# A change to a kernel

A Trainium2 kernel in Tile. Each change is traced through the code before it is run; then its result is given, and at the end why.

## The inputs

From the reference program:

~~~python
D_MODEL = 1024
BATCH = 1
SEQ = 1024
DEPTH = 2
DEC_BATCH = 8
DEC_SEQ = 1
PAST_LEN = 8192
PAGE_SIZE = 128
N_EVEN = (DEPTH + 1) // 2
N_ODD = DEPTH // 2
EPS = 1e-6
A_WIDTH = D_MODEL
A_HEAD_DIM = 64
A_HEADS = A_WIDTH // A_HEAD_DIM
A_GROUPS = 2
A_STATE = 128
A_CONV = 4
A_CONV_DIM = A_WIDTH + 2 * A_GROUPS * A_STATE
SSD_CHUNK = 128
B_WIDTH = D_MODEL
B_CHUNK = 128
B_GROUPS = B_WIDTH // 128
C_WIDTH = D_MODEL
C_CONV = 31
D_WIDTH = D_MODEL
D_HEADS = 16
D_BLOCK = D_WIDTH // D_HEADS
D_CONV = 4
LRU_C = 8.0
EVEN_IN = 2 * A_WIDTH + 2 * A_GROUPS * A_STATE + A_HEADS + 3 * B_WIDTH
EVEN_MIX = A_WIDTH + B_WIDTH
EVEN_SPLITS = [A_WIDTH, A_WIDTH + A_CONV_DIM, A_WIDTH + A_CONV_DIM + A_HEADS,
               A_WIDTH + A_CONV_DIM + A_HEADS + B_WIDTH,
               A_WIDTH + A_CONV_DIM + A_HEADS + 2 * B_WIDTH]
ODD_IN = 3 * C_WIDTH + 2 * D_WIDTH
ODD_MIX = C_WIDTH + D_WIDTH
ODD_SPLITS = [C_WIDTH, 2 * C_WIDTH, 3 * C_WIDTH, 3 * C_WIDTH + D_WIDTH]
~~~

The reference program's inputs, by name, type and shape:

~~~text
x_prompt: float32 [1, 1024, 1024]
x_sample: float32 [8, 1, 1024]
state_ssm: float32 [1, 8, 16, 64, 128]
state_ssd_conv: float32 [1, 8, 3, 1536]
state_ccv: float32 [1, 8, 30, 1024]
state_lru_conv: float32 [1, 8, 3, 1024]
state_lru: float32 [1, 8, 1024]
norm_even: float32 [1, 1024]
w_in_even: float32 [1, 1024, 5648]
ssd_conv_w: float32 [1, 4, 1536]
ssd_conv_b: float32 [1, 1536]
ssd_dt_bias: float32 [1, 16]
ssd_a_log: float32 [1, 16]
ssd_d: float32 [1, 16]
ssd_norm: float32 [1, 1024]
gmlp_ln_g: float32 [1, 1024]
gmlp_ln_b: float32 [1, 1024]
gmlp_w_s: float32 [1, 8, 128, 128]
gmlp_b_s: float32 [1, 8, 128]
w_out_even: float32 [1, 2048, 1024]
norm_odd: float32 [1, 1024]
w_in_odd: float32 [1, 1024, 5120]
ccv_w: float32 [1, 31, 1024]
ccv_b: float32 [1, 1024]
ccv_ln_g: float32 [1, 1024]
ccv_ln_b: float32 [1, 1024]
lru_conv_w: float32 [1, 4, 1024]
lru_conv_b: float32 [1, 1024]
lru_wa: float32 [1, 16, 64, 64]
lru_ba: float32 [1, 1024]
lru_wx: float32 [1, 16, 64, 64]
lru_bx: float32 [1, 1024]
lru_lambda: float32 [1, 1024]
w_out_odd: float32 [1, 2048, 1024]
final_norm: float32 [1024]
~~~

## The kernel

This version passes the check below. Parts that the changes do not touch are left out, as marked.

~~~python
from contextlib import ExitStack
import concourse.bass as bass
import concourse.tile as tile
from concourse import mybir
from concourse._compat import with_exitstack
from concourse.masks import make_identity
F32 = mybir.dt.float32
F32R = mybir.dt.float32r
AF = mybir.ActivationFunctionType
OP = mybir.AluOpType
P = 128
L = 1024
NS = 8
NT = L + NS
CH = NT // 3
NB = 8
NC = 8
EPS = 1e-6
WPRI = 700
NTAG = {"xy": 8, "bc": 4, "S": 1, "xx": 2, "ce": 1, "cb": 2, "ld": 2, "ws": 2, "mt": 4}
RELU_ACT = 4
CPRI = 4000
PROW = {}
# ... lines 24 to 27 left out
    PROW[_n] = _r
    _r += _k
PR_ALL = _r
PROW["bc_w"] = _r
PROW["bc_b"] = _r + 4
PR_BC = _r + 5
S_SSD, S_LRUC, S_LRU, S_BC = 0, 24, 48, 56
SR_ALL, SR_BC = 56, 80
@with_exitstack
def tile_trunk(ctx, tc, a, o):
    nc = tc.nc
    V, S, T, G, SY = nc.vector, nc.scalar, nc.tensor, nc.gpsimd, nc.sync
    cp = ctx.enter_context(tc.tile_pool(name="cp", bufs=1))
    wp = ctx.enter_context(tc.tile_pool(name="wp", bufs=2))
    hp = ctx.enter_context(tc.tile_pool(name="hp", bufs=1))
    sp = ctx.enter_context(tc.tile_pool(name="sp", bufs=2))
    pp = ctx.enter_context(tc.tile_pool(name="pp", bufs=1, space=bass.MemoryType.PSUM))
    dp = ctx.enter_context(tc.tile_pool(name="dp", bufs=1, space=bass.MemoryType.DRAM))
    def blk(tag, name, shape=None, dt=F32):
        return hp.tile(shape or [P, NT], dt, name=name, tag=tag, bufs=NTAG[tag])
    def bank(tag, name):
        return pp.tile([P, 512], F32, name=name, tag=tag, bufs=4 if tag == "mm" else 2)
    def dram(name, shape):
        return dp.tile(shape, F32, name=name, tag=name, bufs=1)
    def rowt(name):
        return sp.tile([38, P], F32, name=name, tag="rows", bufs=3)
    def rowb(src, off, n, parts=P):
        return bass.AP(tensor=src.tensor, offset=src.offset + off, ap=[[0, parts], [1, n]])
    def tok(c):
        return (P, c * P) if c < 8 else (NS, L)
    ident = cp.tile([P, P], F32, name="ident")
    make_identity(nc, ident)
    tri = cp.tile([P, P], F32, name="tri")
    one1 = cp.tile([P, 1], F32, name="one1")
# ... lines 62 to 65 left out
    epsc = cp.tile([P, 1], F32, name="epsc")
    V.memset(epsc, EPS)
    hnh = cp.tile([P, NB, NT], F32R, name="hnh")
    hnl = cp.tile([P, NB, NT], F32R, name="hnl")
    hn = [(hnh[:, k, :], hnl[:, k, :]) for k in range(NB)]
    def load_w(src, name):
        n = src.shape[1]
        with tc.high_priority(WPRI):
            raw = wp.tile([P, NB, n], F32, name="wr_" + name, tag="wr")
            SY.dma_start(raw, src.rearrange("(k p) c -> p k c", p=P))
            wh = wp.tile([P, NB, n], F32R, name="wh_" + name, tag="wh")
            S.copy(wh, raw)
            wl = wp.tile([P, NB, n], F32R, name="wl_" + name, tag="wl")
            V.tensor_sub(wl, raw, wh.bitcast(F32))
        return wh, wl
    def chunk(w, xs, c, name, evac, k0=0):
        wh, wl = w
        ps = bank("mm", f"mm_{name}_{c}")
        cs = slice(c * CH, (c + 1) * CH)
        for i in range(NB):
            k = (i + k0) % NB
            xh, xl = xs[k]
            T.matmul(ps[:, :CH], wh[:, k, :], xh[:, cs], start=i == 0, stop=False)
            T.matmul(ps[:, :CH], wh[:, k, :], xl[:, cs], start=False, stop=False)
            T.matmul(ps[:, :CH], wl[:, k, :], xh[:, cs], start=False, stop=i == NB - 1)
        evac(ps[:, :CH], cs)
    def unit(src, xs, name, evac, k0=0):
        w = load_w(src, name)
        for c in range(3):
            chunk(w, xs, c, name, evac, k0)
    def split(src, h, l):
        S.copy(h, src)
        V.tensor_sub(l, src, h.bitcast(F32))
    def act_evac(dst, func, **kw):
        def f(ps, cs):
            S.activation(dst[:, cs], ps, func, **kw)
        return f
    def copy_evac(dst):
        def f(ps, cs):
            S.copy(dst[:, cs], ps)
        return f
    def rstd_bcast(s, n, name):
        ps = bank("sA", "nst_" + name)
        for c in range(9):
            lo = c * P if c < 8 else NT - P
            T.matmul(ps[:, c:c + 1], s[:, lo:lo + P], one1, start=True, stop=True)
        st = sp.tile([P, 9], F32, name="st_" + name, tag="nst")
        S.activation(st, ps[:, :9], AF.Sqrt, bias=epsc, scale=1.0 / n)
        V.reciprocal(st, st)
        R = blk("mt", "R_" + name)
        for q in range(3):
            ps = bank("sA", f"nb_{name}{q}")
            for c in range(q * 4, min(9, q * 4 + 4)):
                i0 = 0 if c < 8 else P - NS
                T.matmul(ps[:, (c % 4) * P:(c % 4) * P + P - i0], st[:, c:c + 1].to_broadcast([P, P]), ident[:, i0:],
                         start=True, stop=True)
            n = 512 if q < 2 else NS
            S.copy(R[:, q * 512:q * 512 + n], ps[:, :n])
        return R
    x_p, x_s = a["x_prompt"][0], a["x_sample"].rearrange("b t d -> (b t) d")
    w_in_e, w_out_e = a["w_in_even"][0], a["w_out_even"][0]
    w_in_o, w_out_o = a["w_in_odd"][0], a["w_out_odd"][0]
    ZC, XC, DTC, UC, VC, GC = 0, 1024, 2560, 2576, 3600, 4624
    GAC, GBC, GCC, XDC, GDC = 0, 1024, 2048, 3072, 4096
    xts = []
    for c in range(9):
        n = P if c < 8 else NS
        xt = blk("xy" if c < 8 else "ws", f"xt{c}", [P, L])
        SY.dma_start(xt[:n], x_p[c * P:(c + 1) * P] if c < 8 else x_s)
        xts.append(xt)
    gb = blk("ws", "gb", [P, L])
    S.dma_start(gb, rowb(a["norm_even"], 0, L))
    for c in range(9):
        n = P if c < 8 else NS
        xt = xts[c]
        xn = blk("mt", f"xn{c}", [P, L])
        st = sp.tile([P, 1], F32, name=f"xst{c}", tag="xst")
# ... lines 143 to 155 left out
    pc = cp.tile([P, NB, PR_BC], F32, name="pc")
    sc = cp.tile([P, NB, SR_BC], F32, name="sc")
    def pcol(name, j, k=0):
        return pc[:, j, PROW[name] + k:PROW[name] + k + 1]
    def load_params():
        pr = blk("bc", "pr", [P, L])
        for name, r in PROW.items():
            if name in ("bc_w", "bc_b", "ssd_d", "ssd_a_log"):
                continue
            src = a[name]
            if name == "ssd_conv_w":
                S.dma_start(pr[r:r + 4], src[0, :, :L])
                S.dma_start(pr[PROW["bc_w"]:PROW["bc_w"] + 4, :512], src[0, :, L:])
            elif name == "ssd_conv_b":
                S.dma_start(pr[r:r + 1], src[:, :L])
                S.dma_start(pr[PROW["bc_b"]:PROW["bc_b"] + 1, :512], src[:, L:])
            elif len(src.shape) == 3:
                S.dma_start(pr[r:r + src.shape[1]], src[0])
            else:
                S.dma_start(pr[r:r + 1], src)
        hrow = sp.tile([2, 16], F32, name="hrow", bufs=1)
        S.dma_start(hrow[0:1], a["ssd_d"])
        S.dma_start(hrow[1:2], a["ssd_a_log"])
        hexp = blk("bc", "hexp", [2, 16, 64])
        V.tensor_copy(hexp, hrow[:, :, None].to_broadcast([2, 16, 64]))
        S.dma_start(pr[PROW["ssd_d"]:PROW["ssd_d"] + 2], hexp.rearrange("p h e -> p (h e)"))
        sr = blk("bc", "sr", [P, L])
        ssc = a["state_ssd_conv"][0].rearrange("b k c -> (b k) c")
        S.dma_start(sr[S_SSD:S_SSD + 24], ssc[:, :L])
        S.dma_start(sr[S_LRUC:S_LRUC + 24], a["state_lru_conv"][0].rearrange("b k c -> (b k) c"))
        S.dma_start(sr[S_LRU:S_LRU + 8], a["state_lru"][0])
        S.dma_start(sr[S_BC:S_BC + 24, :512], ssc[:, L:])
        for t, dst, rb, ra in ((pr, pc, PR_BC, PR_ALL), (sr, sc, SR_BC, SR_ALL)):
            for q in range(2):
                R = rb if q == 0 else ra
                ps = bank("sA", f"pct{rb}{q}")
                for i in range(4):
                    j = q * 4 + i
                    T.transpose(ps[:, i * P:i * P + R], t[:R, j * P:(j + 1) * P], ident[:R, :R])
                V.tensor_copy(dst[:, q * 4:q * 4 + 4, :R], ps.rearrange("p (i t) -> p i t", i=4)[:, :, :R])
    load_params()
    res0 = dram("res0", [NB, P, NT])
    def keep_x():
        for c in range(9):
            n = P if c < 8 else NS
            xo = blk("ld", f"xo{c}", [P, NB, P])
            for q in range(2):
                ps = bank("sB", f"xT{c}{q}")
                for i in range(4):
                    j = q * 4 + i
                    T.transpose(ps[:, i * P:i * P + n], xts[c][:n, j * P:(j + 1) * P], ident[:n, :n])
                S.copy(xo[:, q * 4:q * 4 + 4, :n], ps.rearrange("p (i t) -> p i t", i=4)[:, :, :n])
            SY.dma_start(res0[:, :, c * P:c * P + n].rearrange("j p t -> p j t"), xo[:, :, :n])
    def tail_rows(t, lo, n, name, *outs):
        ps = bank("sA", "tl_" + name)
        T.transpose(ps[:n, :P], t[:, lo:lo + n], ident)
        rows = rowt("rows_" + name)
        S.copy(rows[:n], ps[:n, :P])
        i = 0
        for dst in outs:
            m = dst.shape[0]
            SY.dma_start(dst, rows[i:i + m])
            i += m
    def conv4(rw, dst, w, bcol, srow, j):
        pw, pb = PROW[w], PROW[bcol]
        col = lambda k: pc[:, j, pw + k:pw + k + 1]
        S.activation(dst, rw, AF.Identity, bias=pc[:, j, pb:pb + 1], scale=col(3))
        for k in range(3):
            d = 3 - k
            V.scalar_tensor_tensor(dst[:, d:L], rw[:, :L - d], col(k), dst[:, d:L], op0=OP.mult, op1=OP.add)
        st = sc[:, j, srow:srow + 24].rearrange("p (b k) -> p k b", k=3)
        for k in range(3):
            V.scalar_tensor_tensor(dst[:, L:], st[:, k, :], col(k), dst[:, L:], op0=OP.mult, op1=OP.add)
    def x_post(rw, col, j, bc, dst, name):
        conv4(rw, dst, "bc_w" if bc else "ssd_conv_w", "bc_b" if bc else "ssd_conv_b", S_BC if bc else S_SSD, j)
        S.activation(dst, dst, AF.Silu)
        tail_rows(rw, L - 3, 11, name, o["ssd_conv_prompt"][0, 0, :, col:col + P], o["ssd_conv_sample"][0, :, 2, col:col + P])
    def x_unit(col, j, bc, dst, name):
        rw = blk("mt", f"rw_{name}")
        unit(w_in_e[:, XC + col:XC + col + P], hn, name, copy_evac(rw))
        x_post(rw, col, j, bc, dst, name)
    Bm, Cm, xy = [None, None], [None, None], [None] * 8
    bcs = dram("bcs", [4, NS, P])
    def b_unit(g):
        Bm[g] = blk("bc", f"B{g}")
        x_unit(1024 + g * P, g, True, Bm[g], f"B{g}")
    def c_unit(g):
        Cm[g] = blk("bc", f"C{g}")
        x_unit(1280 + g * P, 2 + g, True, Cm[g], f"C{g}")
    def bc_rows(g):
        ps = bank("sA", f"bcs{g}")
        T.transpose(ps[:NS, :P], Bm[g][:, L:], ident)
        T.transpose(ps[:NS, P:2 * P], Cm[g][:, L:], ident)
        for i in range(2):
            t = rowt(f"bcr{g}{i}")
            S.copy(t[:NS], ps[:NS, i * P:(i + 1) * P])
            SY.dma_start(bcs[2 * g + i], t[:NS])
    def xj(j):
        xy[j] = blk("xy", f"x{j}")
        x_unit(j * P, j, False, xy[j], f"x{j}")
    Bm[0], Cm[0] = blk("bc", "B0"), blk("bc", "C0")
    rws = [blk("mt", "rw_B0"), blk("mt", "rw_C0")]
    ws = [load_w(w_in_e[:, XC + 1024:XC + 1152], "B0"), load_w(w_in_e[:, XC + 1280:XC + 1408], "C0")]
    for c in range(3):
# ... lines 260 to 263 left out
    dt = cp.tile([P, 144], F32, name="dt")
    dA = cp.tile([P, 128], F32, name="dA")
    csv = cp.tile([P, 128], F32, name="csv")
    dec = cp.tile([P, 128], F32, name="dec")
    dtot = cp.tile([P, 128], F32, name="dtot")
    sel = cp.tile([32, 16], F32, name="sel")
    dtb = cp.tile([P, 16], F32, name="dtb")
    ea = cp.tile([P, 16], F32, name="ea")
    csd = dram("csd", [8, 16, P])
    def softplus(dst, t, n, name):
        tm = blk("ld", "spt_" + name, [P, 4, n])
        e, s, s2, p = (tm[:, i, :] for i in range(4))
        V.scalar_tensor_tensor(e, t, -1.0, t, op0=OP.mult, op1=OP.max)
        S.activation(e, e, AF.Exp, scale=-1.0)
        V.tensor_scalar(s, e, 2.0, None, op0=OP.add)
# ... lines 279 to 284 left out
        V.scalar_tensor_tensor(p, p, 1.0, s, op0=OP.add, op1=OP.mult)
        V.tensor_scalar(e, t, 0.0, None, op0=OP.max)
        V.scalar_tensor_tensor(dst, p, 2.0, e, op0=OP.mult, op1=OP.add)
    def dt_unit():
        draw = blk("mt", "draw", [32, NT])
        with tc.high_priority(WPRI):
            raw = wp.tile([P, NB, 16], F32, name="wr_dt", tag="wr")
            SY.dma_start(raw, w_in_e[:, DTC:DTC + 16].rearrange("(k p) c -> p k c", p=P))
            whl = wp.tile([P, NB, 32], F32R, name="wh_dt", tag="wh")
            S.copy(whl[:, :, :16], raw)
            V.tensor_sub(whl[:, :, 16:], raw, whl[:, :, :16].bitcast(F32))
        for c in range(3):
            ps = bank("mm", f"mm_dt{c}")
            cs = slice(c * CH, (c + 1) * CH)
            for k, (xh, xl) in enumerate(hn):
                T.matmul(ps[:32, :CH], whl[:, k, :], xh[:, cs], start=k == 0, stop=False)
                T.matmul(ps[:16, :CH], whl[:, k, :16], xl[:, cs], start=False, stop=k == NB - 1)
            S.copy(draw[:, cs], ps[:32, :CH])
        V.tensor_add(sel, ident[:32, :16], ident[:32, 16:32])
        S.dma_start(dtb, rowb(a["ssd_dt_bias"], 0, 16))
        S.dma_start(ea, rowb(a["ssd_a_log"], 0, 16))
        S.activation(ea, ea, AF.Exp)
        ps = bank("sA", "dtT")
        T.matmul(ps[:, 128:144], draw[:, :P], sel, start=True, stop=True)
        for c in range(9):
            n, lo = tok(c)
            T.matmul(ps[:n, c * 16:(c + 1) * 16], draw[:, lo:lo + n], sel, start=True, stop=True)
        dtr = blk("ld", "dtr", [P, 144])
        V.tensor_add(dtr.rearrange("p (c h) -> p c h", h=16), ps[:, :144].rearrange("p (c h) -> p c h", h=16),
                     dtb[:, None, :].to_broadcast([P, 9, 16]))
        softplus(dt, dtr, 144, "dt")
        V.scalar_tensor_tensor(dA.rearrange("p (c h) -> p c h", h=16), dt[:, :128].rearrange("p (c h) -> p c h", h=16),
                               -1.0, ea[:, None, :].to_broadcast([P, 8, 16]), op0=OP.mult, op1=OP.mult)
        ps = bank("sA", "cs")
        T.matmul(ps[:, :128], tri, dA, start=True, stop=True)
        T.matmul(ps[:, 128:256], ones, dA, start=True, stop=True)
        V.tensor_copy(csv, ps[:, :128])
        V.tensor_sub(dec, ps[:, 128:256], csv)
        S.activation(dec, dec, AF.Exp)
        S.activation(dtot, ps[:, 128:256], AF.Exp)
        csT = blk("ld", "csT", [16, 8, P])
        for q in range(2):
            ps = bank("sA", f"csT{q}")
            for i in range(4):
                c = q * 4 + i
                T.matmul(ps[:16, i * P:(i + 1) * P], dA[:, c * 16:(c + 1) * 16], tri, start=True, stop=True)
            S.copy(csT[:, q * 4:q * 4 + 4, :], ps[:16].rearrange("p (i t) -> p i t", i=4))
        SY.dma_start(csd.rearrange("c h l -> h c l"), csT)
    st2 = blk("S", "st2", [P, 2, 512])
    def ssd_group(g):
        h0 = g * 8
        st = st2[:, g, :]
        for c in range(NC):
# ... lines 338 to 351 left out
            bt = sp.tile([P, P], F32, name="bt" + tg, tag="bt")
            S.copy(bt, pb[:, :P])
            cbm = sp.tile([P, P], F32, name="cbm" + tg, tag="cbm")
# ... lines 355 to 378 left out
                V.scalar_tensor_tensor(xy[j][:, cs], xy[j][:, cs], pcol("ssd_d", j), py[:, i * P:(i + 1) * P],
                                       op0=OP.mult, op1=OP.add)
# ... lines 381 to 395 left out
    dtc = cp.tile([P, NB, NS], F32, name="dtc")
    dAc = cp.tile([P, NB, NS], F32, name="dAc")
    def sample_dt():
        ps = bank("sA", "dtc")
        dx = blk("ld", "dx", [NS, 16, 64])
        V.tensor_copy(dx, dt[:NS, 128:144, None].to_broadcast([NS, 16, 64]))
        dx = dx.rearrange("p h e -> p (h e)")
        for j in range(NB):
            T.matmul(ps[:, j * NS:(j + 1) * NS], dx[:, j * P:(j + 1) * P], ident[:NS, :NS], start=True, stop=True)
        V.tensor_copy(dtc, ps[:, :64].rearrange("p (j b) -> p j b", j=NB))
        eac = sp.tile([P, NB], F32, name="eac", bufs=1)
        S.activation(eac, pc[:, :, PROW["ssd_a_log"]], AF.Exp)
        V.scalar_tensor_tensor(dAc, dtc, -1.0, eac[:, :, None].to_broadcast([P, NB, NS]), op0=OP.mult, op1=OP.mult)
        S.activation(dAc, dAc, AF.Exp)
    def ssd_sample(g):
        bb = blk("xx", f"bb{g}", [P, NS, P])
        SY.dma_start(bb, rowb(bcs, 2 * g * NS * P, NS * P).rearrange("p (b n) -> p b n", b=NS))
        cb = blk("xx", f"cbb{g}", [P, NS, P])
        SY.dma_start(cb, rowb(bcs, (2 * g + 1) * NS * P, NS * P).rearrange("p (b n) -> p b n", b=NS))
        for i in range(4):
# ... lines 416 to 418 left out
            xd = sp.tile([P, 2, NS], F32, name=f"xds{j}", tag="xds")
# ... lines 420 to 427 left out
            V.scalar_tensor_tensor(xy[j][:, L:], xy[j][:, L:], pcol("ssd_d", j), xd[:, 1], op0=OP.mult, op1=OP.add)
# ... lines 429 to 432 left out
    mv = cp.tile([P, NB, 2], F32, name="mv")
    vsT = cp.tile([P, NB, NS], F32, name="vsT")
# ... lines 435 to 447 left out
        ps = bank("sA", f"vTs{j}")
# ... lines 449 to 452 left out
    def v_norm():
        for c in range(8):
            V.bn_aggr(mv[:, c, :], bst[:, c].rearrange("p j s -> p (j s)"))
        S.activation(mv[:, :, 1], mv[:, :, 1], AF.Sqrt, bias=epsc)
        V.reciprocal(mv[:, :, 1], mv[:, :, 1])
        vs = blk("mt", "vs", [NS, L])
        SY.dma_start(vs, vsd)
        b2 = sp.tile([NS, 2, 6], F32, name="vsb", bufs=1)
        for q in range(2):
            V.bn_stats(b2[:, q, :], vs[:, q * 512:(q + 1) * 512])
        m2 = sp.tile([NS, 2], F32, name="vsm", bufs=1)
        V.bn_aggr(m2, b2.rearrange("p q s -> p (q s)"))
        S.activation(m2[:, 1:2], m2[:, 1:2], AF.Sqrt, bias=epsc[:NS])
        V.reciprocal(m2[:, 1:2], m2[:, 1:2])
        V.tensor_scalar(vs, vs, m2[:, 0:1], m2[:, 1:2], op0=OP.subtract, op1=OP.mult)
        ps = bank("sA", "vsT")
        for j in range(8):
            T.transpose(ps[:, j * NS:(j + 1) * NS], vs[:, j * P:(j + 1) * P], ident[:NS, :NS])
        V.tensor_copy(vsT, ps[:, :64].rearrange("p (j b) -> p j b", j=NB))
        lgb = blk("mt", "lgb", [NS, L])
        S.dma_start(lgb, rowb(a["gmlp_ln_g"], 0, L, NS))
        V.tensor_mul(vs, lgb, vs)
        lbb = blk("mt", "lbb", [NS, L])
        S.dma_start(lbb, rowb(a["gmlp_ln_b"], 0, L, NS))
        V.tensor_add(vs, vs, lbb)
        SY.dma_start(o["gmlp_v_sample"].rearrange("a b t d -> (a b t) d"), vs)
    w00 = cp.tile([P, NB], F32, name="w00")
    gw = cp.tile([P, NB], F32, name="gw")
    mixw = {}
    def mix_weights():
        wsr = blk("ld", "wsr", [P, NB, P])
        S.dma_start(wsr, a["gmlp_w_s"][0].rearrange("g t s -> t g s"))
        wsT = blk("ws", "wsT", [P, NB, P])
        for q in range(2):
            ps = bank("sA", f"wsT{q}")
            for i in range(4):
                T.transpose(ps[:, i * P:(i + 1) * P], wsr[:, q * 4 + i, :], ident)
            V.tensor_mul(wsT[:, q * 4:q * 4 + 4, :], ps.rearrange("p (i t) -> p i t", i=4),
                         tri[:, None, :].to_broadcast([P, 4, P]))
        bsb = blk("ld", "bsb", [P, NB, P])
        S.dma_start(bsb, rowb(a["gmlp_b_s"], 0, L).rearrange("p (g t) -> p g t", g=NB))
        biasT = blk("ws", "biasT", [P, NB, P])
        for q in range(2):
            ps = bank("sA", f"rs{q}")
            T.matmul(ps, ones, wsT[:, q * 4:q * 4 + 4, :].rearrange("p g t -> p (g t)"), start=True, stop=True)
            for i in range(4):
                g = q * 4 + i
                V.scalar_tensor_tensor(biasT[:, g, :], ps[:, i * P:(i + 1) * P], pcol("gmlp_ln_b", g), bsb[:, g, :],
                                       op0=OP.mult, op1=OP.add)
        S.dma_start(w00, bass.AP(tensor=a["gmlp_w_s"].tensor, offset=a["gmlp_w_s"].offset, ap=[[0, P], [P * P, NB]]))
        V.tensor_mul(gw, w00, pc[:, :, PROW["gmlp_ln_g"]])
        mixw["w"], mixw["b"] = wsT, biasT
    mbd = dram("mbd", [NB, P, NT])
    def u_unit(g):
        u = blk("mt", f"u{g}")
        unit(w_in_e[:, UC + g * P:UC + (g + 1) * P], hn, f"u{g}", act_evac(u, AF.Gelu_apprx_tanh))
        vl = blk("ld", f"vl{g}", [P, NB, P])
        SY.dma_start(vl, vd[g])
        for c in range(8):
            V.tensor_scalar(vl[:, c, :], vl[:, c, :], mv[:, c, 0:1], mv[:, c, 1:2], op0=OP.subtract, op1=OP.mult)
        return u, vl
# ... lines 514 to 532 left out
    SY.dma_start(o["ssd_conv_sample"][0, :, 0:2, :], a["state_ssd_conv"][0, :, 1:3, :])
    sample_dt()
    bc_rows(0)
    def after(gens):
        while gens:
            try:
                next(gens[0])
                return
            except StopIteration:
                gens.pop(0)
    def run(seq, gens):
        for f, *args in seq:
            f(*args)
            after(gens)
# ... lines 547 to 556 left out
    for g in range(8):
# ... lines 558 to 563 left out
    def z_unit(j):
        t = blk("mt", f"sz{j}")
        unit(w_in_e[:, ZC + j * P:ZC + (j + 1) * P], hn, f"z{j}", act_evac(t, AF.Silu))
        V.tensor_mul(xy[j], xy[j], t)
        S.activation(t, xy[j], AF.Square)
        return t
    atags = (("bc", "xx"), ("bc", "xx"), ("bc", "ce"), ("bc", "ws"))
    dtags = (("mt", "xx"), ("mt", "xx"), ("mt", "ld"), ("mt", "ld"))
    def pair(tags, i, name):
        return blk(tags[i][0], "h_" + name, dt=F32R), blk(tags[i][1], "l_" + name, dt=F32R)
    def reload(src, dst, tag, name):
        t = blk(tag, name)
        SY.dma_start(t, src)
        split(t, *dst)
    mb, ma = [None] * 8, [None] * 8
    for g in range(2):
        acc = None
        for i in range(4):
# ... lines 582 to 586 left out
            if g == 1:
                mb[i] = pair(atags, i, f"mb{i}")
                reload(mbd[i], mb[i], "ld", f"mbl{i}")
        R = rstd_bcast(acc, 512, f"ga{g}")
        for i in range(4):
            j = g * 4 + i
            V.scalar_tensor_tensor(xy[j], xy[j], pcol("ssd_norm", j), R, op0=OP.mult, op1=OP.mult)
    for i in range(4):
        mb[4 + i] = hn[i]
        reload(mbd[4 + i], mb[4 + i], "ld", f"mbl{4 + i}")
        ma[4 + i] = hn[4 + i]
        split(xy[4 + i], *ma[4 + i])
    def out_pass(w, row0, mixes, res, name, dst, k0=0):
        for j in range(NB):
            r = blk("cb", f"r_{name}{j}")
            SY.dma_start(r, res[j])
            t = dst(j, r)
            def evac(ps, cs, t=t, r=r):
                V.tensor_add(t[:, cs], ps, r[:, cs])
            unit(w[row0:row0 + L, j * P:(j + 1) * P], mixes, f"{name}{j}", evac, k0)
            yield j, t
    res1, res2, res3 = (dram(f"res{i}", [NB, P, NT]) for i in (1, 2, 3))
    for j, t in out_pass(w_out_e, 1024, mb, res0, "ob", lambda j, r: r):
        SY.dma_start(res1[j], t)
    for i in range(4):
        ma[i] = pair(atags, i, f"ma{i}")
        split(xy[i], *ma[i])
    acc, xT2 = None, []
    for j, t in out_pass(w_out_e, 0, ma, res1, "oa", lambda j, r: blk("xy", f"x2_{j}"), 4):
        SY.dma_start(res2[j], t)
        xT2.append(t)
        sq = blk("mt", f"sq{j}")
        S.activation(sq, t, AF.Square)
        if acc is None:
            acc = sq
        else:
            V.tensor_add(acc, acc, sq)
    R = rstd_bcast(acc, 1024, "odd")
    for j in range(NB):
        V.scalar_tensor_tensor(xT2[j], xT2[j], pcol("norm_odd", j), R, op0=OP.mult, op1=OP.mult)
        split(xT2[j], *hn[j])
    ctok = dram("ctok", [NT, L])
    mdd = dram("mdd", [NB, P, NT])
    SY.dma_start(o["ccv_sample"][0, :, 0:29, :], a["state_ccv"][0, :, 1:30, :])
    SY.dma_start(o["lru_conv_sample"][0, :, 0:2, :], a["state_lru_conv"][0, :, 1:3, :])
    cvec = cp.tile([P, NB, 2], F32, name="cvec")
    nl = sp.tile([P, NB], F32, name="nl", bufs=1)
    V.tensor_scalar(nl, pc[:, :, PROW["lru_lambda"]], -1.0, None, op0=OP.mult)
    spl = sp.tile([P, NB], F32, name="spl", bufs=1)
# ... lines 636 to 639 left out
    for q, tag in enumerate(("S", "ws")):
        bd = blk(tag, f"bd{q}", [P, 2, 4, P])
        V.memset(bd, 0.0)
        for m, wn in enumerate(("lru_wa", "lru_wx")):
            for e in range(2):
                src = a[wn]
                for i in range(4):
                    S.dma_start(bd[e * 64:(e + 1) * 64, m, i, e * 64:(e + 1) * 64], src[0, 2 * (q * 4 + i) + e])
        bds.append(bd)
    def c_block(j):
        sb = blk("xy", f"gl{j}")
        unit(w_in_o[:, GBC + j * P:GBC + (j + 1) * P], hn, f"gb{j}", act_evac(sb, AF.Sigmoid))
        def evac(ps, cs):
            V.tensor_mul(sb[:, cs], ps, sb[:, cs])
        unit(w_in_o[:, GAC + j * P:GAC + (j + 1) * P], hn, f"ga{j}", evac)
        js = slice(j * P, (j + 1) * P)
        tail_rows(sb, L - 30, 38, f"cc{j}", o["ccv_prompt"][0, 0, :, js], o["ccv_sample"][0, :, 29, js])
        conv31(j, sb)
    def conv31(j, gl):
        w = lambda k: pcol("ccv_w", j, k)
        c = blk("bc", f"c{j}")
        S.activation(c, gl, AF.Identity, bias=pcol("ccv_b", j), scale=w(30))
        rows = blk("ce", f"ccs{j}", [120, 2, P])
        SY.dma_start(rows, a["state_ccv"][0, :, :, j * P:(j + 1) * P].rearrange("(i b) k c -> (b k) i c", i=2))
        ps = bank("sB", f"ccsT{j}")
        for i in range(2):
            T.transpose(ps[:, i * 120:(i + 1) * 120], rows[:, i, :], ident[:120, :120])
        pr_ = blk("ce", f"ccp{j}", [P, NS, 30])
        V.tensor_mul(pr_, ps[:, :240].rearrange("p (b k) -> p b k", k=30),
                     pc[:, j:j + 1, PROW["ccv_w"]:PROW["ccv_w"] + 30].to_broadcast([P, NS, 30]))
        rd = sp.tile([P, NS], F32, name=f"ccr{j}", tag="ccr")
        V.tensor_reduce(rd, pr_, axis=mybir.AxisListType.X, op=OP.add)
        V.tensor_add(c[:, L:], c[:, L:], rd)
        with tc.high_priority(-CPRI):
            for k in range(29, -1, -1):
                d = 30 - k
                V.scalar_tensor_tensor(c[:, d:L], gl[:, :L - d], w(k), c[:, d:L], op0=OP.mult, op1=OP.add)
        stg = blk("bc", f"cs{j}", [P, NB, P])
        for q in range(2):
            ps = bank("sB", f"cT{j}{q}")
            for i in range(4):
                T.transpose(ps[:, i * P:(i + 1) * P], c[:, (q * 4 + i) * P:(q * 4 + i + 1) * P], ident)
            S.copy(stg[:, q * 4:q * 4 + 4, :], ps.rearrange("p (i t) -> p i t", i=4))
        SY.dma_start(ctok[:L, j * P:(j + 1) * P].rearrange("(i p) c -> p i c", p=P), stg)
        ps = bank("sB", f"cTs{j}")
        T.transpose(ps[:NS, :P], c[:, L:], ident)
        r = blk("ce", f"css{j}", [NS, P])
        S.copy(r, ps[:NS, :P])
        SY.dma_start(ctok[L:, j * P:(j + 1) * P], r)
# ... lines 689 to 698 left out
        bd = bds[j // 4]
# ... lines 700 to 708 left out
        S.activation(av, r, AF.Exp, scale=cvec[:, j, 0:1])
        S.activation(r, r, AF.Tanh, scale=cvec[:, j, 1:2])
        hv = blk("mt", f"hv{j}")
        S.activation(hv, av, AF.Square)
        V.scalar_tensor_tensor(r, hv, 1.0, r, op0=OP.add, op1=OP.mult)
# ... lines 714 to 725 left out
    sgc, md, mc = [], [None] * 8, [None] * 8
# ... lines 727 to 734 left out
    for i in range(4):
        md[4 + i] = hn[i]
        reload(mdd[4 + i], md[4 + i], "cb", f"mdl{4 + i}")
    for j, t in out_pass(w_out_o, 1024, md, res2, "od", lambda j, r: r):
        SY.dma_start(res3[j], t)
    for q in range(3):
        cn = []
        for c in (range(q * 4, q * 4 + 4) if q < 2 else [8]):
# ... lines 743 to 745 left out
            b2 = sp.tile([P, 2, 6], F32, name=f"cb{c}", tag="cbst")
            for e in range(2):
                V.bn_stats(b2[:n, e, :], t[:n, e * 512:(e + 1) * 512])
            m2 = sp.tile([P, 2], F32, name=f"cm{c}", tag="cmv")
# ... lines 750 to 755 left out
        for j in range(8):
# ... lines 757 to 759 left out
            yc = blk("ce", f"yc{j}{q}", [P, 512])
            S.activation(yc[:, :n], ps[:, :n], AF.Silu, bias=pcol("ccv_ln_b", j), scale=pcol("ccv_ln_g", j))
            V.tensor_mul(sgc[j][:, q * 512:q * 512 + n], sgc[j][:, q * 512:q * 512 + n], yc[:, :n])
    for j in range(8):
        mc[j] = hn[4 + j] if j < 4 else pair(dtags, j - 4, f"mc{j}")
        split(sgc[j], *mc[j])
    fb = blk("ws", "fb", [P, L])
    S.dma_start(fb, rowb(a["final_norm"], 0, L))
    xT3 = [t for _, t in out_pass(w_out_o, 0, mc, res3, "oc", lambda j, r: blk("xy", f"x3_{j}"))]
    for c in range(9):
        n, lo = tok(c)
        y = blk("bc", f"y{c}", [P, L])
        st = sp.tile([P, 3], F32, name=f"fst{c}", tag="fst")
# ... lines 773 to 782 left out
        for q in range(2):
            qs = slice(q * 512, (q + 1) * 512)
            V.scalar_tensor_tensor(y[:n, qs], pss[q][:n], st[:n, 2:3], fb[:n, qs], op0=OP.mult, op1=OP.mult)
        SY.dma_start(o["y_prompt"][0, c * P:(c + 1) * P] if c < 8 else o["y_sample"].rearrange("b t d -> (b t) d"), y[:n])
_INS = ['x_prompt', 'x_sample', 'state_ssm', 'state_ssd_conv', 'state_ccv', 'state_lru_conv', 'state_lru',
        'norm_even', 'w_in_even', 'ssd_conv_w', 'ssd_conv_b', 'ssd_dt_bias', 'ssd_a_log', 'ssd_d', 'ssd_norm',
        'gmlp_ln_g', 'gmlp_ln_b', 'gmlp_w_s', 'gmlp_b_s', 'w_out_even',
        'norm_odd', 'w_in_odd', 'ccv_w', 'ccv_b', 'ccv_ln_g', 'ccv_ln_b',
        'lru_conv_w', 'lru_conv_b', 'lru_wa', 'lru_ba', 'lru_wx', 'lru_bx', 'lru_lambda', 'w_out_odd', 'final_norm']
_OUTS = [('y_prompt', (1, 1024, 1024)), ('y_sample', (8, 1, 1024)), ('ssm_prompt', (1, 1, 16, 64, 128)),
# ... lines 793 to 796 left out
def kernel(**inputs):
# ... lines 798 to 802 left out
    for name in _INS:
        v = np.ascontiguousarray(inputs[name])
        arrays[f"in_{name}_dram"] = v
        src = nc.dram_tensor(f"in_{name}_dram", v.shape, mybir.dt.from_np(v.dtype), kind="ExternalInput").ap()
        a[name] = src.rearrange("(o d) -> o d", o=1) if len(v.shape) == 1 else src
    for i, (name, shape) in enumerate(_OUTS):
        o[name] = nc.dram_tensor(f"out_{i}_dram", shape, F32, kind="ExternalOutput").ap()
# ... lines 810 to 814 left out
~~~

## The check

Each version is built for the chip and then run in the instruction-level simulator with its race detector on. The run must end, and the outputs must be finite and agree with the reference within bounds. A version can fail by a data race, a semaphore race, a deadlock, NaN or inf, wrong values, a read of memory that it has not written, or a refusal by the build. The simulator fills memory that was never written with NaN and refuses most reads of bytes that still belong to an earlier tile. Tile gives a tile its slot at its first write; tiles of one tag take their slots in the order in which the code first writes them, while other ready work may be reordered; a deadlock over slots is found when the kernel is built.

## Change 1, to the kernel above

~~~diff
--- before.py
+++ after.py
@@ -68,14 +68,17 @@
     hnh = cp.tile([P, NB, NT], F32R, name="hnh")
     hnl = cp.tile([P, NB, NT], F32R, name="hnl")
     hn = [(hnh[:, k, :], hnl[:, k, :]) for k in range(NB)]
-    def load_w(src, name):
-        n = src.shape[1]
-        with tc.high_priority(WPRI):
-            raw = wp.tile([P, NB, n], F32, name="wr_" + name, tag="wr")
+    def load_w(src, name, tags=None, pri=WPRI):
+        with tc.high_priority(pri):
+            raw = wp.tile([P, NB, P], F32, name="wr_" + name, tag="wr")
             SY.dma_start(raw, src.rearrange("(k p) c -> p k c", p=P))
-            wh = wp.tile([P, NB, n], F32R, name="wh_" + name, tag="wh")
+            if tags is None:
+                wh = wp.tile([P, NB, P], F32R, name="wh_" + name, tag="wh")
+                wl = wp.tile([P, NB, P], F32R, name="wl_" + name, tag="wl")
+            else:
+                wh = blk(tags[0], "wh_" + name, [P, NB, P], F32R)
+                wl = blk(tags[1], "wl_" + name, [P, NB, P], F32R)
             S.copy(wh, raw)
-            wl = wp.tile([P, NB, n], F32R, name="wl_" + name, tag="wl")
             V.tensor_sub(wl, raw, wh.bitcast(F32))
         return wh, wl
     def chunk(w, xs, c, name, evac, k0=0):
@@ -104,37 +107,46 @@
         def f(ps, cs):
             S.copy(dst[:, cs], ps)
         return f
-    def rstd_bcast(s, n, name):
+    def windows(lo, width):
+        out = []
+        for w in range(0, width, P):
+            m = min(P, width - w)
+            out.append((lo + w + m - P, P - m, w))
+        return out
+    def rstd_bcast(R, s, n, lo, width, name):
+        win = windows(lo, width)
         ps = bank("sA", "nst_" + name)
-        for c in range(9):
-            lo = c * P if c < 8 else NT - P
-            T.matmul(ps[:, c:c + 1], s[:, lo:lo + P], one1, start=True, stop=True)
-        st = sp.tile([P, 9], F32, name="st_" + name, tag="nst")
-        S.activation(st, ps[:, :9], AF.Sqrt, bias=epsc, scale=1.0 / n)
+        for i, (w0, _, _) in enumerate(win):
+            T.matmul(ps[:, i:i + 1], s[:, w0:w0 + P], one1, start=True, stop=True)
+        st = sp.tile([P, 9], F32, name="st_" + name, tag="nst")[:, :len(win)]
+        S.activation(st, ps[:, :len(win)], AF.Sqrt, bias=epsc, scale=1.0 / n)
         V.reciprocal(st, st)
-        R = blk("mt", "R_" + name)
-        for q in range(3):
+        for q in range(0, len(win), 4):
             ps = bank("sA", f"nb_{name}{q}")
-            for c in range(q * 4, min(9, q * 4 + 4)):
-                i0 = 0 if c < 8 else P - NS
-                T.matmul(ps[:, (c % 4) * P:(c % 4) * P + P - i0], st[:, c:c + 1].to_broadcast([P, P]), ident[:, i0:],
-                         start=True, stop=True)
-            n = 512 if q < 2 else NS
-            S.copy(R[:, q * 512:q * 512 + n], ps[:, :n])
+            end = 0
+            for i in range(q, min(len(win), q + 4)):
+                _, i0, w = win[i]
+                end = w + P - i0
+                T.matmul(ps[:, w - q * P:end - q * P], st[:, i:i + 1].to_broadcast([P, P]), ident[:, i0:], start=True, stop=True)
+            S.copy(R[:, lo + q * P:lo + end], ps[:, :end - q * P])
         return R
     x_p, x_s = a["x_prompt"][0], a["x_sample"].rearrange("b t d -> (b t) d")
     w_in_e, w_out_e = a["w_in_even"][0], a["w_out_even"][0]
     w_in_o, w_out_o = a["w_in_odd"][0], a["w_out_odd"][0]
     ZC, XC, DTC, UC, VC, GC = 0, 1024, 2560, 2576, 3600, 4624
     GAC, GBC, GCC, XDC, GDC = 0, 1024, 2048, 3072, 4096
-    xts = []
+    xts, ws = [], []
     for c in range(9):
         n = P if c < 8 else NS
         xt = blk("xy" if c < 8 else "ws", f"xt{c}", [P, L])
         SY.dma_start(xt[:n], x_p[c * P:(c + 1) * P] if c < 8 else x_s)
         xts.append(xt)
-    gb = blk("ws", "gb", [P, L])
-    S.dma_start(gb, rowb(a["norm_even"], 0, L))
+        if c == 0:
+            gb = blk("ws", "gb", [P, L])
+            SY.dma_start(gb, rowb(a["norm_even"], 0, L))
+        if c in (2, 3):
+            col = XC + 1024 + (c - 2) * 256
+            ws.append(load_w(w_in_e[:, col:col + P], "BC"[c - 2] + "0", None, 0))
     for c in range(9):
         n = P if c < 8 else NS
         xt = xts[c]
@@ -164,27 +176,27 @@
                 continue
             src = a[name]
             if name == "ssd_conv_w":
-                S.dma_start(pr[r:r + 4], src[0, :, :L])
-                S.dma_start(pr[PROW["bc_w"]:PROW["bc_w"] + 4, :512], src[0, :, L:])
+                SY.dma_start(pr[r:r + 4], src[0, :, :L])
+                SY.dma_start(pr[PROW["bc_w"]:PROW["bc_w"] + 4, :512], src[0, :, L:])
             elif name == "ssd_conv_b":
-                S.dma_start(pr[r:r + 1], src[:, :L])
-                S.dma_start(pr[PROW["bc_b"]:PROW["bc_b"] + 1, :512], src[:, L:])
+                SY.dma_start(pr[r:r + 1], src[:, :L])
+                SY.dma_start(pr[PROW["bc_b"]:PROW["bc_b"] + 1, :512], src[:, L:])
             elif len(src.shape) == 3:
-                S.dma_start(pr[r:r + src.shape[1]], src[0])
+                SY.dma_start(pr[r:r + src.shape[1]], src[0])
             else:
-                S.dma_start(pr[r:r + 1], src)
+                SY.dma_start(pr[r:r + 1], src)
         hrow = sp.tile([2, 16], F32, name="hrow", bufs=1)
-        S.dma_start(hrow[0:1], a["ssd_d"])
-        S.dma_start(hrow[1:2], a["ssd_a_log"])
+        SY.dma_start(hrow[0:1], a["ssd_d"])
+        SY.dma_start(hrow[1:2], a["ssd_a_log"])
         hexp = blk("bc", "hexp", [2, 16, 64])
         V.tensor_copy(hexp, hrow[:, :, None].to_broadcast([2, 16, 64]))
-        S.dma_start(pr[PROW["ssd_d"]:PROW["ssd_d"] + 2], hexp.rearrange("p h e -> p (h e)"))
+        SY.dma_start(pr[PROW["ssd_d"]:PROW["ssd_d"] + 2], hexp.rearrange("p h e -> p (h e)"))
         sr = blk("bc", "sr", [P, L])
         ssc = a["state_ssd_conv"][0].rearrange("b k c -> (b k) c")
-        S.dma_start(sr[S_SSD:S_SSD + 24], ssc[:, :L])
-        S.dma_start(sr[S_LRUC:S_LRUC + 24], a["state_lru_conv"][0].rearrange("b k c -> (b k) c"))
-        S.dma_start(sr[S_LRU:S_LRU + 8], a["state_lru"][0])
-        S.dma_start(sr[S_BC:S_BC + 24, :512], ssc[:, L:])
+        SY.dma_start(sr[S_SSD:S_SSD + 24], ssc[:, :L])
+        SY.dma_start(sr[S_LRUC:S_LRUC + 24], a["state_lru_conv"][0].rearrange("b k c -> (b k) c"))
+        SY.dma_start(sr[S_LRU:S_LRU + 8], a["state_lru"][0])
+        SY.dma_start(sr[S_BC:S_BC + 24, :512], ssc[:, L:])
         for t, dst, rb, ra in ((pr, pc, PR_BC, PR_ALL), (sr, sc, SR_BC, SR_ALL)):
             for q in range(2):
                 R = rb if q == 0 else ra
@@ -193,7 +205,6 @@
                     j = q * 4 + i
                     T.transpose(ps[:, i * P:i * P + R], t[:R, j * P:(j + 1) * P], ident[:R, :R])
                 V.tensor_copy(dst[:, q * 4:q * 4 + 4, :R], ps.rearrange("p (i t) -> p i t", i=4)[:, :, :R])
-    load_params()
     res0 = dram("res0", [NB, P, NT])
     def keep_x():
         for c in range(9):
@@ -253,9 +264,9 @@
     def xj(j):
         xy[j] = blk("xy", f"x{j}")
         x_unit(j * P, j, False, xy[j], f"x{j}")
+    load_params()
     Bm[0], Cm[0] = blk("bc", "B0"), blk("bc", "C0")
     rws = [blk("mt", "rw_B0"), blk("mt", "rw_C0")]
-    ws = [load_w(w_in_e[:, XC + 1024:XC + 1152], "B0"), load_w(w_in_e[:, XC + 1280:XC + 1408], "C0")]
     for c in range(3):
         for i in range(2):
             chunk(ws[i], hn, c, "BC"[i] + "0", copy_evac(rws[i]))
@@ -301,8 +312,8 @@
                 T.matmul(ps[:16, :CH], whl[:, k, :16], xl[:, cs], start=False, stop=k == NB - 1)
             S.copy(draw[:, cs], ps[:32, :CH])
         V.tensor_add(sel, ident[:32, :16], ident[:32, 16:32])
-        S.dma_start(dtb, rowb(a["ssd_dt_bias"], 0, 16))
-        S.dma_start(ea, rowb(a["ssd_a_log"], 0, 16))
+        SY.dma_start(dtb, rowb(a["ssd_dt_bias"], 0, 16))
+        SY.dma_start(ea, rowb(a["ssd_a_log"], 0, 16))
         S.activation(ea, ea, AF.Exp)
         ps = bank("sA", "dtT")
         T.matmul(ps[:, 128:144], draw[:, :P], sel, start=True, stop=True)
@@ -470,10 +481,10 @@
             T.transpose(ps[:, j * NS:(j + 1) * NS], vs[:, j * P:(j + 1) * P], ident[:NS, :NS])
         V.tensor_copy(vsT, ps[:, :64].rearrange("p (j b) -> p j b", j=NB))
         lgb = blk("mt", "lgb", [NS, L])
-        S.dma_start(lgb, rowb(a["gmlp_ln_g"], 0, L, NS))
+        SY.dma_start(lgb, rowb(a["gmlp_ln_g"], 0, L, NS))
         V.tensor_mul(vs, lgb, vs)
         lbb = blk("mt", "lbb", [NS, L])
-        S.dma_start(lbb, rowb(a["gmlp_ln_b"], 0, L, NS))
+        SY.dma_start(lbb, rowb(a["gmlp_ln_b"], 0, L, NS))
         V.tensor_add(vs, vs, lbb)
         SY.dma_start(o["gmlp_v_sample"].rearrange("a b t d -> (a b t) d"), vs)
     w00 = cp.tile([P, NB], F32, name="w00")
@@ -481,7 +492,7 @@
     mixw = {}
     def mix_weights():
         wsr = blk("ld", "wsr", [P, NB, P])
-        S.dma_start(wsr, a["gmlp_w_s"][0].rearrange("g t s -> t g s"))
+        SY.dma_start(wsr, a["gmlp_w_s"][0].rearrange("g t s -> t g s"))
         wsT = blk("ws", "wsT", [P, NB, P])
         for q in range(2):
             ps = bank("sA", f"wsT{q}")
@@ -490,7 +501,7 @@
             V.tensor_mul(wsT[:, q * 4:q * 4 + 4, :], ps.rearrange("p (i t) -> p i t", i=4),
                          tri[:, None, :].to_broadcast([P, 4, P]))
         bsb = blk("ld", "bsb", [P, NB, P])
-        S.dma_start(bsb, rowb(a["gmlp_b_s"], 0, L).rearrange("p (g t) -> p g t", g=NB))
+        SY.dma_start(bsb, rowb(a["gmlp_b_s"], 0, L).rearrange("p (g t) -> p g t", g=NB))
         biasT = blk("ws", "biasT", [P, NB, P])
         for q in range(2):
             ps = bank("sA", f"rs{q}")
@@ -499,7 +510,7 @@
                 g = q * 4 + i
                 V.scalar_tensor_tensor(biasT[:, g, :], ps[:, i * P:(i + 1) * P], pcol("gmlp_ln_b", g), bsb[:, g, :],
                                        op0=OP.mult, op1=OP.add)
-        S.dma_start(w00, bass.AP(tensor=a["gmlp_w_s"].tensor, offset=a["gmlp_w_s"].offset, ap=[[0, P], [P * P, NB]]))
+        SY.dma_start(w00, bass.AP(tensor=a["gmlp_w_s"].tensor, offset=a["gmlp_w_s"].offset, ap=[[0, P], [P * P, NB]]))
         V.tensor_mul(gw, w00, pc[:, :, PROW["gmlp_ln_g"]])
         mixw["w"], mixw["b"] = wsT, biasT
     mbd = dram("mbd", [NB, P, NT])
@@ -530,7 +541,6 @@
     dt_unit()
     for j in range(4):
         xj(j)
-    SY.dma_start(o["ssd_conv_sample"][0, :, 0:2, :], a["state_ssd_conv"][0, :, 1:3, :])
     sample_dt()
     bc_rows(0)
     def after(gens):
@@ -554,6 +564,9 @@
     run([(v_unit, 5), (v_unit, 6), (v_unit, 7)], gens)
     v_norm()
     mix_weights()
+    SY.dma_start(o["ssd_conv_sample"][0, :, 0:2, :], a["state_ssd_conv"][0, :, 1:3, :])
+    SY.dma_start(o["ccv_sample"][0, :, 0:29, :], a["state_ccv"][0, :, 1:30, :])
+    SY.dma_start(o["lru_conv_sample"][0, :, 0:2, :], a["state_lru_conv"][0, :, 1:3, :])
     for g in range(8):
         u, vl = u_unit(g)
         after(gens)
@@ -587,7 +600,7 @@
             if g == 1:
                 mb[i] = pair(atags, i, f"mb{i}")
                 reload(mbd[i], mb[i], "ld", f"mbl{i}")
-        R = rstd_bcast(acc, 512, f"ga{g}")
+        R = rstd_bcast(blk("mt", f"R{g}"), acc, 512, 0, NT, f"ga{g}")
         for i in range(4):
             j = g * 4 + i
             V.scalar_tensor_tensor(xy[j], xy[j], pcol("ssd_norm", j), R, op0=OP.mult, op1=OP.mult)
@@ -596,39 +609,69 @@
         reload(mbd[4 + i], mb[4 + i], "ld", f"mbl{4 + i}")
         ma[4 + i] = hn[4 + i]
         split(xy[4 + i], *ma[4 + i])
-    def out_pass(w, row0, mixes, res, name, dst, k0=0):
-        for j in range(NB):
+    def out_pass(w, row0, mixes, res, name, dst, k0=0, extra=(), full=None, part=None):
+        nb = NB - (len(extra) + 2 if extra else 0)
+        def prep(j, tags=None, pri=WPRI):
+            wt = load_w(w[row0:row0 + L, j * P:(j + 1) * P], f"{name}{j}", tags, pri)
             r = blk("cb", f"r_{name}{j}")
             SY.dma_start(r, res[j])
             t = dst(j, r)
-            def evac(ps, cs, t=t, r=r):
+            def evac(ps, cs):
                 V.tensor_add(t[:, cs], ps, r[:, cs])
-            unit(w[row0:row0 + L, j * P:(j + 1) * P], mixes, f"{name}{j}", evac, k0)
-            yield j, t
+            return wt, t, evac
+        for j in range(nb):
+            wt, t, evac = prep(j)
+            for c in range(3):
+                chunk(wt, mixes, c, f"{name}{j}", evac, k0)
+            full(j, t)
+        us = [prep(j, (None, None, *extra)[j - nb]) for j in range(nb, NB)]
+        for c in range(3) if us else ():
+            for i, (wt, t, evac) in enumerate(us):
+                chunk(wt, mixes, c, f"{name}{nb + i}", evac, k0)
+            part(c, [(nb + i, t) for i, (_, t, _) in enumerate(us)])
     res1, res2, res3 = (dram(f"res{i}", [NB, P, NT]) for i in (1, 2, 3))
-    for j, t in out_pass(w_out_e, 1024, mb, res0, "ob", lambda j, r: r):
-        SY.dma_start(res1[j], t)
+    def store_to(dst):
+        return lambda j, t: SY.dma_start(dst[j], t)
+    out_pass(w_out_e, 1024, mb, res0, "ob", lambda j, r: r, full=store_to(res1))
     for i in range(4):
         ma[i] = pair(atags, i, f"ma{i}")
         split(xy[i], *ma[i])
-    acc, xT2 = None, []
-    for j, t in out_pass(w_out_e, 0, ma, res1, "oa", lambda j, r: blk("xy", f"x2_{j}"), 4):
+    xT2 = [None] * NB
+    nrm = {}
+    def xdst(j, r):
+        xT2[j] = blk("xy", f"x2_{j}")
+        return xT2[j]
+    def oa_full(j, t):
         SY.dma_start(res2[j], t)
-        xT2.append(t)
         sq = blk("mt", f"sq{j}")
         S.activation(sq, t, AF.Square)
-        if acc is None:
-            acc = sq
+        if j == 0:
+            nrm["acc"] = sq
         else:
-            V.tensor_add(acc, acc, sq)
-    R = rstd_bcast(acc, 1024, "odd")
-    for j in range(NB):
-        V.scalar_tensor_tensor(xT2[j], xT2[j], pcol("norm_odd", j), R, op0=OP.mult, op1=OP.mult)
-        split(xT2[j], *hn[j])
+            V.tensor_add(nrm["acc"], nrm["acc"], sq)
+    def oa_part(c, ts):
+        cs = slice(c * CH, (c + 1) * CH)
+        acc = nrm["acc"]
+        if c == 0:
+            nrm["sq"] = blk("mt", "sqp")
+        for i, (j, t) in enumerate(ts):
+            sq = nrm["sq"][:, (i + c) % 3 * CH:((i + c) % 3 + 1) * CH]
+            S.activation(sq, t[:, cs], AF.Square)
+            V.tensor_add(acc[:, cs], acc[:, cs], sq)
+            if c == 2:
+                SY.dma_start(res2[j], t)
+        if c == 0:
+            nrm["R"] = blk("mt", "Rodd")
+            nrm["tmp"] = blk("mt", "hntmp")
+        R, tmp = nrm["R"], nrm["tmp"]
+        rstd_bcast(R, acc, 1024, c * CH, CH, f"odd{c}")
+        for j in range(NB):
+            ts_ = slice((j % 3) * CH, (j % 3 + 1) * CH)
+            V.scalar_tensor_tensor(tmp[:, ts_], xT2[j][:, cs], pcol("norm_odd", j), R[:, cs], op0=OP.mult, op1=OP.mult)
+            split(tmp[:, ts_], hnh[:, j, cs], hnl[:, j, cs])
+    out_pass(w_out_e, 0, ma, res1, "oa", xdst, 4, (("ld", "ld"), ("S", "ws")), oa_full, oa_part)
     ctok = dram("ctok", [NT, L])
     mdd = dram("mdd", [NB, P, NT])
-    SY.dma_start(o["ccv_sample"][0, :, 0:29, :], a["state_ccv"][0, :, 1:30, :])
-    SY.dma_start(o["lru_conv_sample"][0, :, 0:2, :], a["state_lru_conv"][0, :, 1:3, :])
     cvec = cp.tile([P, NB, 2], F32, name="cvec")
     nl = sp.tile([P, NB], F32, name="nl", bufs=1)
     V.tensor_scalar(nl, pc[:, :, PROW["lru_lambda"]], -1.0, None, op0=OP.mult)
@@ -644,14 +687,24 @@
             for e in range(2):
                 src = a[wn]
                 for i in range(4):
-                    S.dma_start(bd[e * 64:(e + 1) * 64, m, i, e * 64:(e + 1) * 64], src[0, 2 * (q * 4 + i) + e])
+                    SY.dma_start(bd[e * 64:(e + 1) * 64, m, i, e * 64:(e + 1) * 64], src[0, 2 * (q * 4 + i) + e])
         bds.append(bd)
     def c_block(j):
         sb = blk("xy", f"gl{j}")
-        unit(w_in_o[:, GBC + j * P:GBC + (j + 1) * P], hn, f"gb{j}", act_evac(sb, AF.Sigmoid))
-        def evac(ps, cs):
+        wb = load_w(w_in_o[:, GBC + j * P:GBC + (j + 1) * P], f"gb{j}")
+        wa = load_w(w_in_o[:, GAC + j * P:GAC + (j + 1) * P], f"ga{j}")
+        eb = act_evac(sb, AF.Sigmoid)
+        def ea_(ps, cs):
             V.tensor_mul(sb[:, cs], ps, sb[:, cs])
-        unit(w_in_o[:, GAC + j * P:GAC + (j + 1) * P], hn, f"ga{j}", evac)
+        if j == 0:
+            for c in range(3):
+                chunk(wb, hn, c, f"gb{j}", eb)
+                chunk(wa, hn, c, f"ga{j}", ea_)
+        else:
+            for c in range(3):
+                chunk(wb, hn, c, f"gb{j}", eb)
+            for c in range(3):
+                chunk(wa, hn, c, f"ga{j}", ea_)
         js = slice(j * P, (j + 1) * P)
         tail_rows(sb, L - 30, 38, f"cc{j}", o["ccv_prompt"][0, 0, :, js], o["ccv_sample"][0, :, 29, js])
         conv31(j, sb)
@@ -735,8 +788,6 @@
     for i in range(4):
         md[4 + i] = hn[i]
         reload(mdd[4 + i], md[4 + i], "cb", f"mdl{4 + i}")
-    for j, t in out_pass(w_out_o, 1024, md, res2, "od", lambda j, r: r):
-        SY.dma_start(res3[j], t)
     for q in range(3):
         cn = []
         for c in (range(q * 4, q * 4 + 4) if q < 2 else [8]):
@@ -760,15 +811,22 @@
             yc = blk("ce", f"yc{j}{q}", [P, 512])
             S.activation(yc[:, :n], ps[:, :n], AF.Silu, bias=pcol("ccv_ln_b", j), scale=pcol("ccv_ln_g", j))
             V.tensor_mul(sgc[j][:, q * 512:q * 512 + n], sgc[j][:, q * 512:q * 512 + n], yc[:, :n])
-    for j in range(8):
-        mc[j] = hn[4 + j] if j < 4 else pair(dtags, j - 4, f"mc{j}")
+    for j in range(4):
+        mc[j] = hn[4 + j]
+        split(sgc[j], *mc[j])
+    out_pass(w_out_o, 1024, md, res2, "od", lambda j, r: r, full=store_to(res3))
+    for j in range(4, 8):
+        mc[j] = pair(dtags, j - 4, f"mc{j}")
         split(sgc[j], *mc[j])
     fb = blk("ws", "fb", [P, L])
-    S.dma_start(fb, rowb(a["final_norm"], 0, L))
-    xT3 = [t for _, t in out_pass(w_out_o, 0, mc, res3, "oc", lambda j, r: blk("xy", f"x3_{j}"))]
-    for c in range(9):
+    SY.dma_start(fb, rowb(a["final_norm"], 0, L))
+    xT3 = [None] * NB
+    def x3dst(j, r):
+        xT3[j] = blk("xy", f"x3_{j}")
+        return xT3[j]
+    def final_tok(c):
         n, lo = tok(c)
-        y = blk("bc", f"y{c}", [P, L])
+        y = blk(("ce", "S", "ws")[c % 3], f"y{c}", [P, L])
         st = sp.tile([P, 3], F32, name=f"fst{c}", tag="fst")
         pss = []
         for q in range(2):
@@ -784,6 +842,10 @@
             qs = slice(q * 512, (q + 1) * 512)
             V.scalar_tensor_tensor(y[:n, qs], pss[q][:n], st[:n, 2:3], fb[:n, qs], op0=OP.mult, op1=OP.mult)
         SY.dma_start(o["y_prompt"][0, c * P:(c + 1) * P] if c < 8 else o["y_sample"].rearrange("b t d -> (b t) d"), y[:n])
+    def oc_part(c, ts):
+        for t in ((0, 1), (2, 3, 4), (5, 6, 7, 8))[c]:
+            final_tok(t)
+    out_pass(w_out_o, 0, mc, res3, "oc", x3dst, 0, (("bc", "bc"), ("bc", "bc")), lambda j, t: None, oc_part)
 _INS = ['x_prompt', 'x_sample', 'state_ssm', 'state_ssd_conv', 'state_ccv', 'state_lru_conv', 'state_lru',
         'norm_even', 'w_in_even', 'ssd_conv_w', 'ssd_conv_b', 'ssd_dt_bias', 'ssd_a_log', 'ssd_d', 'ssd_norm',
         'gmlp_ln_g', 'gmlp_ln_b', 'gmlp_w_s', 'gmlp_b_s', 'w_out_even',
~~~

### Trace

**Step 1. The hunks in order.**
- `load_w`: takes `tags` and `pri`; width fixed at P; wh and wl come from `wp`, or from `blk` tags.
- `rstd_bcast`: caller passes R, `lo`, `width`; new `windows`; banks "sA", tile "nst".
- Head: `gb` loaded after xt0 (tag "ws"); the B0 and C0 weights loaded at c = 2, 3 (tags wr, wh, wl).
- `load_params`: queue S to SY; the call moves below `xj` (three "bc" tiles, two "sA" banks in turn).
- `dt_unit`, `v_norm`, `mix_weights`, `bds`, `fb`: S.dma_start becomes SY.dma_start.
- Three state-to-output DRAM copies move to after `mix_weights`.
- `out_pass`: no longer a generator; `prep`, `full`, `part`, `extra`; tags "cb", "xy", "mm", wr, wh, wl, plus the extra ones.
- "oa" norm: done per 344-column chunk, writing hnh and hnl in place.
- `c_block`: loads both weights first, and interleaves chunks for j = 0.
- "od" moves after the layer-norm loop; mc[0..3] is split before it, mc[4..7] after.
- Final tokens: become `final_tok`, called from `oc_part`, y in "ce", "S", "ws".

**Step 2. Weights and head.** Is the fixed width P legal? The printed calls slice `j * P:(j + 1) * P`, `XC + col:XC + col + P` or the like, all 128 wide, and the 16-wide dt load has its own code. Calls in `v_unit`, `g_unit` and `d_block` are partly left out. The first two `load_w` calls take both slots of wr, wh and wl, and their readers are the first six `chunk` calls, which come before `dt_unit`. Tag "ws" gets `gb` and then xt8, which is two tiles in two slots. Nothing stalls here.

**Step 3. Parameters.** Does anything read `pc` before `load_params()` in its new place? The functions in between are only defined there, and B0 and C0 post-processing comes after. The tiles pr, hexp and sr use three of the four "bc" slots, and B0 and C0 follow once some are released. The left-out lines 143 to 155 cannot have used `pc`, since it is allocated just after them. Closed by the position of the call.

**Step 4. `windows`.** For lo=0, width=1032: w = 0, 128, ..., 896 give (w, 0, w), and w=1024 has m=8, giving (904, 120, 1024). For q=8 the output is `ps[:, 0:8]`, copied to R[:, 1024:1032]. For lo=344, width=344 the windows are (344, 0, 0), (472, 0, 128), (560, 40, 256); `end` is 256+88 = 344, so R[:, 344:688] is filled. The last chunk has lo=688, and its last window is 904..1032. No window leaves its own chunk, so acc columns not yet summed are not read. Token w0+i0 equals lo+w, so the values land on the right columns.

**Step 5. In-place hn in "oa".** Chunk c of `part` writes `hnh[:, j, cs]` while ma[4..7] is hn[4..7]. Do later matmuls still need those bytes? Columns `cs` of chunk c are read by the four units' chunk c, issued earlier in the code, and by the full units, which came before. Tile tracks write-after-read. Chunks c+1 read other columns. The values are safe.

**Step 6. Slots in the grouped part of `out_pass`.** With `extra` of length 2, nb = 8 − (2+2) = 4. Then

`us = [prep(j, (None, None, *extra)[j - nb]) for j in range(nb, NB)]`

prepares j = 4, 5, 6, 7. Weights: j=4 and 5 take the two wh and two wl slots after units 2 and 3 release them; for "oa", j=6 takes both "ld" slots and j=7 takes "S" and one "ws". In "ws", ma[3]'s low half holds the other slot. The raw tiles die after `tensor_sub`, so two wr slots serve four loads.

The residual is different: `r = blk("cb", f"r_{name}{j}")`, filled by `SY.dma_start(r, res[j])`. `NTAG` is not touched by the diff and has `"cb": 2`. Can four r tiles share two slots?

**Step 7. Lifetime of r4.** `evac` does `V.tensor_add(t[:, cs], ps, r[:, cs])`, with t a separate "xy" tile in "oa". It is called through

`for c in range(3) if us else ():` / `for i, (wt, t, evac) in enumerate(us):`

so r4 is last read at c=2, i=0, the ninth chunk of twelve. r5 is last read at the tenth. A slot is released only after all accessors of its tile. So r6's DMA waits for the evacuation of chunk (c=2, j=4), and r7's for (2, 5).

**Step 8. Can (2, 4) run first?** Other ready work may be reordered, so the question is whether its resources are free. Its destination is `bank("mm", ...)`, with `bufs=4`, and "mm" tiles are first written in code order: (0,4), (0,5), (0,6), (0,7), (1,4), (1,5), (1,6), (1,7), (2,4).
- (0,4) and (0,5) evacuate with r4 and r5, so two banks come free.
- (0,6) and (0,7) cannot be evacuated: r6 and r7 have no slot. Two banks stay held.
- (1,4) and (1,5) use the two free banks, evacuate, and release.
- (1,6) and (1,7) take those banks and also wait on r6 and r7. All four are now held.
- (2,4) has no bank.

If slots were handed out in strict rotation, (1,6) would already block on the bank of (0,6). Either way the cycle is: r6 needs r4's slot; r4 needs the evacuation of (2,4); (2,4) needs an "mm" bank; the banks wait on r6 and r7. Nothing else in `oa_part` can release a "cb" slot, since it never touches r4 or r5 beyond those evacuations.

**Step 9. Does "oc" escape?** It passes `(("bc", "bc"), ("bc", "bc"))`, so its weights fit four "bc" slots, but the same `prep` takes four "cb" tiles. The same cycle would arise. "ob" and "od" pass no `extra`, so nb = 8 and `us` is empty; they run one unit at a time, with at most two r tiles needed.

**Step 10. Remaining places.** The three DRAM-to-DRAM copies write outputs whose other writers cover different rows (0:29 against 29, 0:2 against 2). `c_block` holds two weight sets, which fits bufs=2. In `final_tok`, y rotates over three tags and shares no tag with the weights. mc[0..3] uses hn[4..7] while md uses hn[0..3], so moving "od" between the splits overwrites nothing.

**Step 11. Weighing.** The space of new tiles hardly grows, as they sit in existing tags, and no illegal operand turned up in the printed lines. The one finding is the "cb" cycle in "oa", which holds on every schedule because four live residual tiles need two slots and the four banks cannot bridge three chunks. It should be met when Tile allocates slots, before any simulation. The forecast is a deadlock found at the build.

Verdict before the run: it deadlocks (chance of passing: 4 in 100).

### Result

The version deadlocked.

~~~text
DeadlockException: Deadlock detected!
Tile ccs0_7986 (needed by I-7987, InstDMACopy from kernel.py::716) is waiting for a slot of tag 'ce' of pool 'hp' (bufs=1); all of that tag's slots are held by l_ma2_6891.
Tile spt_lam_7754 (needed by I-7755, InstTensorScalarPtr from kernel.py::287) is waiting for a slot of tag 'ld' of pool 'hp' (bufs=2); all of that tag's slots are held by wh_oa6_7281, wl_oa6_7282.
Tile r_oa6_7285 (needed by I-7286, InstDMACopy from kernel.py::617) is waiting for a slot of tag 'cb' of pool 'hp' (bufs=2); all of that tag's slots are held by r_oa4_7267, r_oa5_7276.
Tile bd0_7773 (needed by I-7774, InstMemset from kernel.py::685) is waiting for a slot of tag 'S' of pool 'hp' (bufs=1); all of that tag's slots are held by wh_oa7_7290.
Tile bd1_7791 (needed by I-7792, InstMemset from kernel.py::685) is waiting for a slot of tag 'ws' of pool 'hp' (bufs=2); all of that tag's slots are held by l_ma3_6895, wl_oa7_7291.
Tile wr_gb1_8046 (needed by I-8047, InstDMACopy from kernel.py::74) is waiting for a slot of tag 'wr' of pool 'wp' (bufs=2); all of that tag's slots are held by wr_ga0_7816, wr_gb0_7810.
Tile wh_gb0_7812 (needed by I-7814, InstTensorCopy from kernel.py::81) is waiting for a slot of tag 'wh' of pool 'wp' (bufs=2); all of that tag's slots are held by wh_oa4_7263, wh_oa5_7272.
Tile mm_oa4_2_7596 (needed by I-7597, InstMatmult from kernel.py::91) is waiting for a slot of tag 'mm' of pool 'pp' (bufs=4); all of that tag's slots are held by mm_oa6_0_7349, mm_oa6_1_7500, mm_oa7_0_7375, mm_oa7_1_7526.
If the tiles on a line above must be live at the same time, raise bufs= for their tag or give some of them another tag.
  line 872, in kernel: with tile.TileContext(nc, schedule_with_timeline_sim=True) as tc:
~~~

## Trying a fix

Steps 6 to 8 found this fault: tile r_oa6_7285 waits for a "cb" slot held by r_oa4_7267 and r_oa5_7276, and mm_oa4_2_7596 waits for banks held by four oa6 and oa7 chunks. Step 9's "oc" shares it. Grouped residuals must stop using "cb"; their own "xy" tiles can receive them.

~~~diff
--- before.py
+++ after.py
@@ -614,7 +614,9 @@
         def prep(j, tags=None, pri=WPRI):
             wt = load_w(w[row0:row0 + L, j * P:(j + 1) * P], f"{name}{j}", tags, pri)
-            r = blk("cb", f"r_{name}{j}")
+            r = blk("cb", f"r_{name}{j}") if j < nb else None
+            t = dst(j, r)
+            if r is None:
+                r = t
             SY.dma_start(r, res[j])
-            t = dst(j, r)
             def evac(ps, cs):
                 V.tensor_add(t[:, cs], ps, r[:, cs])
~~~

Grouped units 4 to 7 of "oa" and "oc" load each residual into its own x2 or x3 tile and add in place, so each evacuation needs no "cb" slot and the banks drain. Eight "xy" tiles match eight slots, and no space is added. The risk is a later cycle that the first one hid, in the moved "od" or in left-out lines of the layer norm or `final_tok`; it looks modest. Chance of passing: 82 in 100.

The patched version passed the check.

The pass confirms that the grouped units of "oa" and "oc" no longer wait on "cb", and that no further fault stops the check; the patched version was not run on a chip. The patch cures the fault and keeps the grouping. It gives up separate residual tiles there, so those loads wait for a free "xy" slot. Units 0 to 3 of both passes keep "cb", as do "ob" and "od".

## Why change 1 failed

The rule, from the message and the code: tiles live together need as many slots, or other tags. The slots of a tag are given in the order of first writes, so chunk (2, 4) gets a bank only after (0, 6), (0, 7), (1, 6) and (1, 7), which hold all four banks and wait for residuals. The earlier kernel ran `unit` to its end per j, so two slots were enough.

On a chip. The build stops while the instructions are being ordered, so no program exists and nothing reaches a chip.

The trace in hindsight. The forecast was right, and steps 6 to 8 decided it. Step 11 has a wrong count in its words: it says that four live residual tiles "need two slots", but they need four and the tag has two. Steps 6 to 8 count this rightly. Step 9's same cycle in "oc" was never shown by a run, since the build stopped with "oa" blocked; the patched version takes the grouped residuals off "cb" there too, and passes. Step 2's remark on `v_unit`, `g_unit` and `d_block` rests on left-out lines.

To carry over. When a loop over units is turned into chunk-outer, unit-inner order, count every tile each unit holds until its last chunk, residuals as well as weights, against the slots of its tag and the PSUM banks.
